# A change to a kernel

A Trainium2 kernel in raw Bass. Each change is traced through the code before it is run; then its result is given, and at the end why.

## The inputs

From the reference program:

~~~python
D_MODEL = 1024
BATCH = 1
SEQ = 512
DEPTH = 2
N_MIXERS = 2
N_GDN_LAYERS = (DEPTH + N_MIXERS - 1) // N_MIXERS
N_MLA_LAYERS = DEPTH // N_MIXERS
GDN_HEADS = 8
GDN_HEAD_DIM = 128
GDN_KEY_DIM = GDN_HEADS * GDN_HEAD_DIM
GDN_VALUE_DIM = GDN_HEADS * GDN_HEAD_DIM
GDN_CONV = 4
GDN_CHUNK = 64
GDN_IN = 2 * GDN_KEY_DIM + 2 * GDN_VALUE_DIM + 2 * GDN_HEADS
MLA_HEADS = 8
MLA_NOPE = 128
MLA_ROPE = 64
MLA_V = 128
MLA_Q_RANK = 384
MLA_KV_RANK = 256
MLA_IN = MLA_Q_RANK + MLA_KV_RANK + MLA_ROPE
ROPE_THETA = 10000.0
Q_BLOCK = 128
D_FF = ((8 * D_MODEL + 3 * 256 - 1) // (3 * 256)) * 256
N_MOD = 6
EPS = 1e-6
CHUNK = 64
MEM_LEN = 256
NEG_INF = -1e30
A_Q_HEADS = 8
A_KV_HEADS = 2
A_HEAD_DIM = 64
A_WINDOW = 128
A_WIN_CHUNKS = A_WINDOW // CHUNK
A_WIDTH = A_Q_HEADS * A_HEAD_DIM
B_HEADS = 4
B_KEY_DIM = 128
B_VAL_DIM = 128
B_WIDTH = B_HEADS * B_VAL_DIM
ROT_BASE = 10000.0
C_WIDTH = D_MODEL
C_CONV = 3
X_HEADS = 4
X_HEAD_DIM = D_MODEL // X_HEADS
ODD_IN = 4 * C_WIDTH
def setup_inputs(seed=0):
    out = dict(first_inputs(seed))
    for name, value in second_inputs(seed + 1).items():
        if name != "x":
            out[name + "_2"] = value
    return out
def setup_inputs(seed=0):
    import zlib
    import numpy as np
    out = dict(_drawn_inputs(seed))
    spreads = {}
    factors = {'gdn_norm_g': 3.212,
     'mla_q_norm_g': 8.0,
     'mla_kv_norm_g': 6.393,
     'e_norm_2': 5.453,
     'e_sink_2': 64.0,
     'o_norm_2': 17.451,
     'o_conv_b_2': 64.0,
     'c_norm_2': 8.0,
     'c_mem_norm_2': 8.0,
     'final_norm_2': 29.912}
    for name, (base, spread) in spreads.items():
        noise = np.random.default_rng([zlib.crc32(name.encode()), seed]).standard_normal(out[name].shape)
        drawn = base * np.exp(spread * noise) if base else spread * noise
        out[name] = __import__('jax').numpy.asarray(drawn.astype(out[name].dtype))
    for name, factor in factors.items():
        out[name] = (out[name] * factor).astype(out[name].dtype)
    return out
~~~

## The kernel

This version passes the check below. Parts that the changes do not touch are left out, as marked.

~~~python
from contextlib import ExitStack, contextmanager
import numpy as np
import concourse.bass as bass
from concourse import mybir
ALU = mybir.AluOpType
ACT = mybir.ActivationFunctionType
AX_X = mybir.AxisListType.X
F32 = mybir.dt.float32
F32R = mybir.dt.float32r
I32 = mybir.dt.int32
P = 128
T = 512
TT = T // P
# ... lines 14 to 24 left out
HALF = 64
TABLES = ["ident", "ones", "upto", "decay_neg", "strict", "causal_neg", "band_neg0", "band_neg1"]
HALF_TABLES = ["ident64"] + [f"level{n}" for n in range(6)]
def tables():
# ... lines 29 to 49 left out
    ang = (inv[:, None] * np.arange(T, dtype=f)[None, :]).astype(f).astype(np.float64)
# ... lines 51 to 73 left out
SLAB0, USE0 = {}, {}
_s = _u = 0
for _name, _n in PLAN:
    SLAB0[_name], USE0[_name] = _s, _u
# ... lines 78 to 88 left out
TWO_PI = 2 * np.pi
# ... lines 90 to 96 left out
class Own:
    def __init__(self, eng, sem):
        self.eng, self.sem, self.base, self.off, self.n = eng, sem, 0, 0, 0
    def __call__(self, ins):
        ins.then_inc(self.sem, 1)
        self.n += 1
        return self.n
    def settle(self, n=None):
        self.eng.wait_ge(self.sem, self.off + self.base + (self.n if n is None else n))
# ... lines 106 to 115 left out
def build(nc, a, out):
    ctx = ExitStack()
    with ctx:
        def sb(name, shape, dt=F32):
            return ctx.enter_context(nc.sbuf_tensor(name, shape, dt))
        def sem(name):
            return ctx.enter_context(nc.semaphore(name))
# ... lines 123 to 132 left out
        WIDE = sb("WIDE", [P, 8, T])
        adaw = [WIDE[:, 4 * n:4 * n + 4].rearrange("p (r a) t -> p r (a t)", r=ADA_ROWS) for n in range(2)]
        cbc = sb("cbc", [P, D])
        A = sb("A", [P, 18, T])
        sq = sb("sq", [P, 2, T])
        tb = sb("tb", [P, 2, T])
        yt = sb("yt", [P, T])
# ... lines 140 to 167 left out
        S = sb("S", [P, 2, P])
# ... lines 169 to 172 left out
        banks = [ctx.enter_context(nc.psum_tensor(f"bank{n}", [P, T], F32)) for n in range(3)]
        B34 = ctx.enter_context(nc.psum_tensor("bank34", [P, 2, T], F32))
        B56 = ctx.enter_context(nc.psum_tensor("bank56", [P, 2, T], F32))
        B7 = ctx.enter_context(nc.psum_tensor("bank7", [P, T], F32))
        acc, SS, B3, B4, B5, B6 = banks[:2], banks[2], B34[:, 0], B34[:, 1], B56[:, 0], B56[:, 1]
# ... lines 178 to 180 left out
        rope_cos, rope_sin, kr = A[:, 16], A[:, 17], A[:, 5]
        qn, qr, kn = (A[:, 0:2], WIDE[:, 2:4]), (A[:, 2], WIDE[:, 4]), (A[:, 3:5], WIDE[:, 5:7])
        vt = tuple(v.rearrange("p a (b c) -> p (a b) c", c=2 * P) for v in (A[:, 6:8], WIDE[:, 0:2]))
        l_prob = (A[:, 8:10], A[:, 10:12])
        l_pT = tuple(v.rearrange("p a c -> p (a c)") for v in (A[:, 12:14], A[:, 14:16]))
        def latent_use(i, item):
            n = 7 * i + item
            return n % 2, USE0["mla"] // 2 + n // 2
# ... lines 189 to 199 left out
        slab_done = sem("slab_done")
        taken = [sem(f"taken{n}") for n in range(2)]
# ... lines 202 to 217 left out
        l_sc, l_nm, l_exp, l_pn, l_tr, l_pt, l_pv = (
            sem(n) for n in ("l_sc", "l_nm", "l_exp", "l_pn", "l_tr", "l_pt", "l_pv"))
# ... lines 220 to 351 left out
        def _(pool):
            def split(s, n):
                raw, high, low = stage[s % 2], wH[s % WSLOTS], wL[s % WSLOTS]
                pool.wait_ge(w_loaded[s % 2], (s // 2 + 1) * 16)
                if s >= WSLOTS:
                    pool.wait_ge(slab_done, s - WSLOTS + 1)
                pool.tensor_scalar(high[:, 0:n], raw[:, 0:n], 1.0, 0.0, ALU.mult, ALU.add).then_inc(w_high, 1)
# ... lines 359 to 373 left out
        def _(pe):
            pe.sem_inc(tr_ready, 2)
            pe.sem_inc(pv_done, 2)
            def free(b, uses):
                pe.wait_ge(taken[b], uses + 1)
# ... lines 379 to 388 left out
            def slab(s, slot, uses, xh, xl, kc=KD, n=T):
                pe.wait_ge(w_split, s + 1)
                free(slot, uses)
                product(acc[slot], s, xh, xl, kc, n).then_inc(slab_done, 1)
            def pair_chunks(s, uses, chunks):
                for c in chunks:
# ... lines 395 to 402 left out
                    if k == KD - 1:
                        mm.then_inc(slab_done, 1)
            def first_pair(which, s, uses, sums=None):
# ... lines 406 to 408 left out
                for k in range(KD):
# ... lines 410 to 412 left out
                    for j in range(2):
# ... lines 414 to 417 left out
                        if k == KD - 1:
                            mm.then_inc(slab_done, 1)
            def turn_over(bank, tiles, width=P):
                for n, tile in enumerate(tiles):
                    mm = pe.transpose(bank[:, n * width:(n + 1) * width], tile, ident)
                return mm
# ... lines 424 to 427 left out
            def final_squares():
                pe.wait_ge(fsq_summed, 6)
                pe.matmul(B7[:], ones, tb[:, 1, :], start=True, stop=False)
                pe.wait_ge(fsq_ready, KD)
                pe.matmul(B7[:], ones, tb[:, 0, :], start=False, stop=True).then_inc(fss_done, 1)
# ... lines 433 to 437 left out
            def out_turn(k):
# ... lines 439 to 441 left out
                turn_over((B4, B5)[k % 2], [A[:, k, t * P:(t + 1) * P] for t in range(TT)]).then_inc(turned, 1)
# ... lines 443 to 449 left out
            def residual(name, xh, xl, kc, ready, count, r=None, behind=None):
                s0, u0 = SLAB0[name], USE0[name]
                def turn(i, first=False):
                    for j in range(2):
                        if first and j == 0:
                            pe.wait_ge(w_split, s0 + 1)
                            free(0, u0 // 2)
                            for k in range(kc):
                                pe.wait_ge(ready, count - kc + k + 1)
                                h, l = (w[:, k, :] for w in halves(s0, kc))
                                pe.matmul(acc[0][:], h, xh[:, k, :], start=k == 0, stop=False)
                                pe.matmul(acc[0][:], h, xl[:, k, :], start=False, stop=False)
                                mm = pe.matmul(acc[0][:], l, xh[:, k, :], start=False, stop=k == kc - 1)
                            mm.then_inc(slab_done, 1)
# ... lines 464 to 484 left out
            def ffn(f, r):
                for part, (k0, n) in enumerate(PARTS):
                    name = f"f{f}{part}up"
                    s0, u0 = SLAB0[name], USE0[name]
                    for i in range(n):
                        if i == 0 and part == 0:
# ... lines 491 to 494 left out
                        if f == 1 and part == 0 and 3 <= i < 7:
                            memory(0, i - 3)
                    residual(f"f{f}{part}down", uH, uL, n, u_ready, FK * f + k0 + n, r if part == 2 and f == 0 else None)
# ... lines 498 to 504 left out
            for k in range(KD):
                if k >= 2:
                    pe.wait_ge(x_ready, k - 1)
                turn_over((B4, B5)[k % 2], [xtok[:, t, k * P:(k + 1) * P] for t in range(TT)]).then_inc(turned, 1)
# ... lines 509 to 516 left out
            mm.then_inc(slab_done, 2)
# ... lines 518 to 545 left out
            def head(i, ahead):
# ... lines 547 to 558 left out
                for t in range(TT):
                    c = slice(t * P, (t + 1) * P)
# ... lines 561 to 566 left out
                for t in range(TT):
                    c = slice(t * P, (t + 1) * P)
                    mm = pe.matmul(B4[:, c], k_[:, c], q[:, c], start=True, stop=True)
                mm.then_inc(g["gram"], 1)
                turn_over(B7, [k_[:, t * P:(t + 1) * P] for t in range(TT)]).then_inc(g["ktr"], 1)
# ... lines 572 to 575 left out
                for n in range(1, 6):
# ... lines 577 to 579 left out
                    if n == 2:
                        if i:
                            pe.wait_ge(yt_ready, i)
                        turn_over(B6, [vraw[:, t * P:(t + 1) * P] for t in range(TT)]).then_inc(g["vtr"], 1)
# ... lines 584 to 600 left out
                for t in range(TT):
                    c = slice(t * P, (t + 1) * P)
# ... lines 603 to 606 left out
                for t in range(TT):
                    c = slice(t * P, (t + 1) * P)
# ... lines 609 to 645 left out
            def latent(i, steps):
                s = SLAB0["mla"] + i * 3
                for c in steps:
                    item, k = divmod(c, 3) if c < 9 else (3 + (c - 9) // 2, (c - 9) % 2)
                    b, uses = latent_use(i, item)
                    if k == 0:
                        if item in (0, 2, 3):
                            pe.wait_ge(w_split, s + max(item - 1, 0) + 1)
                        free(b, uses)
                    if item < 3:
                        at = P * item if item < 2 else 0
                        h, l = (w[:, k, at:at + P] for w in halves(s + item // 2, 3, 256 if item < 2 else P))
                        pe.matmul(acc[b][:], h, cqH[:, k, :], start=k == 0, stop=False)
                        pe.matmul(acc[b][:], h, cqL[:, k, :], start=False, stop=False)
                        mm = pe.matmul(acc[b][:], l, cqH[:, k, :], start=False, stop=k == 2)
                    elif item < 5:
                        at = P * (item - 3)
                        h, l = (w[:, k, at:at + P] for w in halves(s + 2, 2, 512))
                        pe.matmul(acc[b][:], h, ckH[:, k, :], start=k == 0, stop=False)
                        pe.matmul(acc[b][:], h, ckL[:, k, :], start=False, stop=False)
                        mm = pe.matmul(acc[b][:], l, ckH[:, k, :], start=False, stop=k == 1)
                    else:
                        t = 2 * (item - 5) + k
                        rows, o = slice(t * P, (t + 1) * P), acc[b][:, k * 2 * P:(k + 1) * 2 * P]
# ... lines 670 to 674 left out
                    if k == (2 if item < 3 else 1):
                        mm.then_inc(slab_done if item in (1, 2, 6) else m["part"], 1)
            def out_step(name, n, k, ready):
# ... lines 678 to 683 left out
                for j in range(2):
                    h, l = (w[:, k, :] for w in halves(s + j))
                    pe.matmul(acc[j][:], h, yH[:, k, :], start=n == 0, stop=False)
                    pe.matmul(acc[j][:], h, yL[:, k, :], start=False, stop=False)
                    mm = pe.matmul(acc[j][:], l, yH[:, k, :], start=False, stop=n == KD - 1)
                    if n == KD - 1:
                        mm.then_inc(slab_done, 1)
# ... lines 691 to 694 left out
            def latent_scores(u):
                i, t = divmod(u, TT)
                c, n = slice(t * P, (t + 1) * P), (t + 1) * P
                if t == 0:
                    pe.wait_ge(m["q"], i + 1)
                    for item in (1, 3, 4):
                        b, uses = latent_use(i, item)
                        free(b, uses + 1)
                if u:
                    pe.wait_ge(l_exp, u)
                for hh in range(2):
                    pe.matmul(B34[:, hh, 0:n], qn[i % 2][:, hh, c], kn[i % 2][:, hh, 0:n], start=True, stop=False)
                for hh in range(2):
                    half = slice(64 * hh, 64 * hh + 64)
                    mm = pe.matmul(B34[:, hh, 0:n], qr[i % 2][half, c], kr[half, 0:n], start=False, stop=True)
# ... lines 710 to 734 stand in the diff
                    u = i * TT + t
                    latent_scores(u)
                    for part in range(2):
                        if i < 3:
# ... lines 739 to 745 stand in the diff
                        if u:
                            (latent_turn, latent_values)[part](u - 1)
            first_pair("mix1", SLAB0["mla_in"], USE0["mla_in"] // 2)
            for j in range(2, 6):
                slab(SLAB0["mla_in"] + j, j % 2, (USE0["mla_in"] + j) // 2, hH, hL)
                if j == 3:
                    latent_squares(range(3))
            latent_squares(range(3, 5))
            pe.wait_ge(m["clo"], 3)
            latent(0, range(9))
# ... lines 756 to 768 left out
            def attend(base, units, score, widths, pv, fill=None):
                for u in range(units + 2):
# ... lines 771 to 773 left out
                    if 1 <= u <= units:
# ... lines 775 to 780 left out
                        turn_over((B5, B6)[w % 2], [Pb[:, t * P:(t + 1) * P] for t in range(widths[w])]).then_inc(tr_ready, 1)
# ... lines 782 to 790 left out
            turn_over(B7, [A[:, 1, t * P:(t + 1) * P] for t in range(TT)]).then_inc(m["kvt"], 1)
            pair_chunks(SLAB0["e_a0"], USE0["e_a0"] // 2, range(2 * KD))
            def window_scores(u):
                i, t = divmod(u, TT)
                c, keys = slice(t * P, (t + 1) * P), slice(max(t - 1, 0) * P, (t + 1) * P)
                if t == 0:
                    pe.wait_ge(m["g"], 4)
                    pe.wait_ge(taken[0], e_slab(i - 1, 0)[1] + 2)
                if u:
                    pe.wait_ge(e_nm, u)
                for hh in range(2):
                    half = slice(64 * hh, 64 * hh + 64)
                    mm = pe.matmul(B34[:, hh, 0:keys.stop - keys.start], e_q[i % 2][half, c], e_k[i // 2][half, keys],
                                   start=True, stop=True)
                mm.then_inc(e_sc, 1)
            def window_turn(u):
# ... lines 807 to 811 left out
                turn_over(B5, [Pb[:, hh, b * P:(b + 1) * P] for hh in range(2) for b in range(n)]).then_inc(e_tr, 1)
            def window_values(u):
                i, t = divmod(u, TT)
                c, n = slice(t * P, (t + 1) * P), min(t, 1) + 1
# ... lines 816 to 820 left out
                for b in range(n):
                    for hh in range(2):
                        at = (t - n + 1 + b) * P + 64 * (i // 2)
                        mm = pe.matmul(B7[64 * hh:64 * hh + 64, c], e_v[:, at:at + 64],
                                       A[:, PT[u % 2], (hh * n + b) * P:(hh * n + b + 1) * P], start=b == 0, stop=b == n - 1)
                mm.then_inc(e_pv, 1)
            def ret_turn(j):
                pe.wait_ge(taken[0], r_slab(j, 2)[1] + 2)
                if j:
                    pe.wait_ge(r_ors, j)
                turn_over(SS, [r_v[:, t * P:(t + 1) * P] for t in range(TT)]).then_inc(r_vt, 1)
# ... lines 832 to 848 left out
            def e_window(i):
# ... lines 850 to 854 left out
                for t in range(TT):
# ... lines 856 to 868 left out
                    if i:
                        if t == 1:
                            ret_scores(j, 2)
                        elif t == 2:
                            ret_values(j, 2)
                        elif t == 3:
# ... lines 875 to 878 left out
                    elif i and t == 1:
                        ret_values(j, 1)
                    elif t == 3:
# ... lines 882 to 963 left out
        def _(act):
# ... lines 965 to 990 left out
            def residual(name, r, gain=None, final=None, out=False):
                u0 = USE0[name] // 2
                act.wait_ge(ss_done, SS0[r])
                for k in range(KD):
                    act.wait_ge(taken[k % 2], u0 + k // 2 + 2)
                    if gain is not None:
                        act.activation(hH[:, k, :], xT[:, k, :], ACT.Copy, scale=gain[:, k:k + 1]).then_inc(hh_ready, 1)
                    if out:
                        act.activation(A[:, k], xT[:, k, :], ACT.Copy, scale=col["final2"][:, k:k + 1]).then_inc(f_norm, 1)
# ... lines 1000 to 1002 left out
                    if final is not None:
                        if k >= 2:
                            act.wait_ge(fsq_summed, k - 1)
                        act.activation(tb[:, 0 if k else 1, :], xT[:, k, :], ACT.Square, scale=final[:, k:k + 1]).then_inc(fsq_ready, 1)
                    if out and k:
                        out_chunk(k - 1)
            def out_chunk(k):
                act.wait_ge(turned, 9 + k + 1)
                act.activation(otok[:, :, k * P:(k + 1) * P], (B4, B5)[k % 2][:].rearrange("p (t c) -> p t c", c=P),
                               ACT.Copy).then_inc(turned_out, 1)
            def high_y(n, chunk, src=None):
                if src is None:
                    act.wait_ge(yt_ready, n - YT_SKIP[0] + 1)
                    src = yt[:]
                act.activation(yH[:, chunk, :], src, ACT.Copy).then_inc(yh_ready, 1)
            YT_SKIP = [0]
            def copy_sum(b, s, out, func=ACT.Copy, n=T, wait=slab_done):
                if func == ACT.Silu:
                    act.preload_act_table_set(SILU)
                act.wait_ge(wait, s + 1)
                act.activation(out, acc[b][:, 0:n], func).then_inc(taken[b], 1)
# ... lines 1024 to 1026 left out
            def memory_rows(r):
# ... lines 1028 to 1035 left out
                for t in range(2):
                    ins = act.activation(mtok[:, t], mtok[:, t], ACT.Copy, scale=mss[:, 2 + t:3 + t])
                ins.then_inc(m["mem"], 1)
            def memory_high(r, n):
                act.wait_ge(x_memp, r * 4 + n + 1)
                for k in range(2):
                    f = 2 * n + k
                    act.activation(memH[:, f], (B3, B7)[n % 2][:, k * MEM:(k + 1) * MEM], ACT.Copy,
                                   scale=col[f"cm{r}"][:, f:f + 1]).then_inc(x_memhi, 1)
            def ffn(f, r):
                for part, (k0, n) in enumerate(PARTS):
                    s0, u0 = SLAB0[f"f{f}{part}up"], USE0[f"f{f}{part}up"] // 2
                    for i in range(n):
# ... lines 1049 to 1055 stand in the diff
                        if f == 1 and part == 0 and i == 1:
                            memory_rows(0)
                        if f == 1 and part == 0 and 3 <= i < 7:
                            memory_high(0, i - 3)
                residual(f"f{f}2down", r, *((gain2, col["final"]) if f else ()))
            act.wait_ge(c_in, 16)
            act.activation(cbc[:], cbc[:], ACT.Silu).then_inc(m["c"], 1)
            for k in range(KD):
                act.wait_ge(turned, k + 2)
                act.activation(xT[:, k, :], (B4, B5)[k % 2][:], ACT.Copy).then_inc(x_ready, 1)
# ... lines 1066 to 1085 left out
            def head_sum(i, j):
                row, b = (q, k_, vraw)[j], j % 2
                act.wait_ge(slab_done, SLAB0["gdn"] + i * 4 + j + 1)
                act.activation(pads[:, j, 3:3 + T], acc[b][:], ACT.Copy)
                if i:
                    act.wait_ge(*((g["qd"], i), (g["ktr"], i), (g["vtr"], i))[j])
                act.activation(row, acc[b][:], ACT.Copy, scale=cw[:, j * 8 + i, 3:4]).then_inc(taken[b], 1)
# ... lines 1093 to 1099 left out
            def head_rnorms(i):
                for j, (bank, times) in enumerate(((B3, 1.0), (B7, P ** -0.5))):
                    inv_sqrt(g["ss"], i * 2 + j + 1, tb[:, j, :], bank[:], 1.0, times, load=False).then_inc(g["rn"], 1)
            def head_gate(i):
                copy_sum(1, SLAB0["gdn"] + i * 4 + 3, gs[i % 2])
# ... lines 1105 to 1113 left out
            def head(i, ahead):
# ... lines 1115 to 1118 left out
                act.wait_ge(taken[1], USE0["gdn"] // 2 + i * 2 + 3)
# ... lines 1120 to 1123 left out
                act.activation(wT, B3[:], ACT.Copy, scale=-1.0).then_inc(g["wt"], 1)
                for t in range(TT):
                    c = slice(t * P, (t + 1) * P)
                    act.wait_ge(g["v_ps"], i * 4 + t + 1)
                    act.activation(vn[:, c], B4[:, c], ACT.Copy).then_inc(g["vn"], 1)
                    if ahead:
# ... lines 1130 to 1132 left out
                        elif t == 1:
                            head_square(i + 1, 0)
                        elif t == 2:
# ... lines 1136 to 1164 left out
            def latent_in(j):
                copy_sum(j % 2, SLAB0["mla_in"] + j, A[:, 11 + j])
                act.wait_ge(taken[j % 2], (USE0["mla_in"] + j) // 2 + 2)
                act.activation(A[:, 6 + j], A[:, 11 + j], ACT.Square).then_inc(m["sq"], 1)
            def latent_high(js):
                for j in js:
                    act.wait_ge(m["c"], j + 2)
                    act.activation(cqH[:, j, :] if j < 3 else ckH[:, j - 3, :], A[:, j], ACT.Copy).then_inc(m["chi"], 1)
            for j in range(4):
                latent_in(j)
            inv_sqrt(m["ss"], 3, tb[:, 0, :], B3[:], 1.0 / 384).then_inc(m["rs"], 1)
            latent_high(range(3))
            latent_in(4)
            inv_sqrt(m["ss"], 5, tb[:, 1, :], B4[:], 1.0 / 256, load=False).then_inc(m["rs"], 1)
            latent_high(range(3, 5))
            def attend(base, units, scale, widths, pt=None):
                for u in range(units + 1):
# ... lines 1182 to 1187 left out
                    if u >= 1:
                        w = u - 1
                        act.wait_ge(tr_ready, base + w + 3)
                        n = widths[w] * P
                        if pt is None:
                            act.wait_ge(pv_done, base + w + 1)
                            act.activation(A[:, PT[w % 2], 0:n], (B5, B6)[w % 2][:, 0:n], ACT.Copy).then_inc(pt_ready, 1)
                        else:
                            act.activation(pt(w), (B5, B6)[w % 2][:, 0:n].rearrange("p (b c) -> p b c", c=P),
                                           ACT.Copy).then_inc(pt_ready, 1)
            def latent_out(i, item):
# ... lines 1199 to 1232 stand in the diff
                latent_exp(u)
                if i:
                    latent_copy(u - 1)
                    latent_y(i - 1)
                if i < 3:
                    latent_out(i + 1, 0)
                latent_exp(u + 1)
                latent_copy(u)
# ... lines 1241 to 1246 stand in the diff
                    latent_out(i + 1, 4)
                latent_exp(u + 3)
                latent_copy(u + 2)
                if i < 3:
                    latent_out(i + 1, 5)
                    latent_out(i + 1, 6)
            latent_copy(4 * TT - 1)
            latent_y(3)
            YT_SKIP[0] = 8
            residual("mla_out", 3)
# ... lines 1257 to 1263 left out
            act.activation(A[:, 2], B7[:], ACT.Copy).then_inc(m["vtok"], 1)
            act.wait_ge(taken[0], USE0["e_kv"] // 2 + 2)
            for grp in range(2):
                for half in range(2):
                    act.activation(e_k[grp][64 * half:64 * half + 64], A[64 * grp:64 * grp + 64, 0], ACT.Copy).then_inc(m["g"], 1)
            def window_exp(u):
# ... lines 1270 to 1272 left out
                for hh in range(2):
                    act.activation(Pb[:, hh, 0:n], Pb[:, hh, 0:n], ACT.Exp, bias=enm[:, b, hh:hh + 1],
                                   accum_out=ers[:, b, hh:hh + 1])
                act.activation(esk[:, b], esk[:, b], ACT.Exp).then_inc(e_exp, 1)
            def window_copy(u):
# ... lines 1278 to 1281 left out
                act.activation(A[:, PT[u % 2], 0:n], B5[:, 0:n], ACT.Copy).then_inc(e_pt, 1)
            def window_silu(i):
                act.wait_ge(taken[1], e_slab(i - 1, 1)[1] + 2)
                act.activation(e_g[i % 2], e_g[i % 2], ACT.Silu).then_inc(e_sil, 1)
            def ret_silu(j):
                act.wait_ge(taken[1], r_slab(j, 3)[1] + 2)
                act.activation(r_g[j % 2], r_g[j % 2], ACT.Silu).then_inc(r_sil, 1)
            def ret_norm(j):
                act.wait_ge(r_pv, j * 4 + 4)
                act.activation(sq[:, 0, :], B6[:], ACT.Square).then_inc(r_osq, 1)
                inv_sqrt(r_oss, j + 1, tb[:, 1, :], SS[:], 1.0 / P, load=False).then_inc(r_ors, 1)
                high_y(17 + 2 * j, 4 + j)
            def e_window(i):
# ... lines 1295 to 1316 left out
                if i < 4:
                    act.wait_ge(r_vt, i + 1)
                    act.activation(r_tok, SS[:], ACT.Copy).then_inc(r_vtok, 1)
# ... lines 1320 to 1323 left out
            def cross(r):
                def keys(s):
                    for c in range(2):
                        copy_sum(c, s + c, A[:, 2, c * MEM:(c + 1) * MEM], n=MEM)
# ... lines 1328 to 1361 left out
            for t in (0, 1):
                act.activation(otok[:, t], otok[:, t], ACT.Copy, scale=mss[:, t:t + 1]).then_inc(scaled_out[t], 1)
        @block.vector
        def _(dve):
            own = Own(dve, dve_own)
            for b in range(2):
                dve.sem_inc(taken[b], 1)
# ... lines 1369 to 1374 left out
            def ada_sum(n, rows=range(ADA_ROWS)):
                if 0 in rows:
                    dve.wait_ge(ada_loaded[n % 2], (n // 2 + 1) * 16)
                for row in rows:
                    at, w = n * ADA_ROWS + row, adaw[n % 2][:, row]
                    ins = dve.tensor_tensor_reduce(out=w, in0=w, in1=cbc[:], scale=1.0, scalar=vec[:, at:at + 1], op0=ALU.mult,
                                                   op1=ALU.add, accum_out=modT[:, at:at + 1])
                if ADA_ROWS - 1 in rows:
                    ins.then_inc(ada_summed, 1)
            def gain_of(n, gain, at):
                dve.wait_ge(ada_summed, (at + 8) // ADA_ROWS)
                own(dve.scalar_tensor_tensor(out=gainA[:, n], in0=modT[:, at:at + 8], scalar=1.0, in1=gain,
                                             op0=ALU.add, op1=ALU.mult))
            def norm(which, gain, shift):
# ... lines 1389 to 1394 left out
                def low(k, j):
                    dve.wait_ge(hh_ready, 8 * n + k + 1)
                    dve.scalar_tensor_tensor(out=hL[:, k, :], in0=tn[j][:], scalar=shift[:, k:k + 1],
                                             in1=hH[:, k, :].bitcast(F32), op0=ALU.add, op1=ALU.subtract).then_inc(h_ready, 1)
# ... lines 1399 to 1408 left out
            def residual(name, gate, r=None, gain=None, norm=None, final=False):
                s0, u0 = SLAB0[name], USE0[name]
                def add_square(k):
                    if r is not None and 1 <= k < KD - 1:
# ... lines 1413 to 1415 left out
                        dve.tensor_tensor(sq[:, 1, :], sq[:, 1, :], sq[:, 0, :], ALU.add).then_inc(sq_summed, 1)
                def add_final(k):
                    if final and 1 <= k < KD - 1:
# ... lines 1419 to 1421 left out
                        dve.tensor_tensor(tb[:, 1, :], tb[:, 1, :], tb[:, 0, :], ALU.add).then_inc(fsq_summed, 1)
                for k in range(KD):
                    dve.wait_ge(slab_done, s0 + k + 1)
                    dve.scalar_tensor_tensor(out=xT[:, k, :], in0=acc[k % 2][:], scalar=gate[:, k:k + 1], in1=xT[:, k, :],
                                             op0=ALU.mult, op1=ALU.add).then_inc(taken[k % 2], 1)
# ... lines 1427 to 1434 left out
            def scaled(b, s, out, by=late):
                dve.wait_ge(slab_done, s + 1)
                return dve.tensor_tensor(out, acc[b][:], by, ALU.mult)
            def low_y(n, chunk, src=None):
                dve.wait_ge(yh_ready, n + 1)
                dve.tensor_tensor(yL[:, chunk, :], yt[:] if src is None else src, yH[:, chunk, :].bitcast(F32),
                                  ALU.subtract).then_inc(y_ready, 1)
                dve.wait_ge(y_ready, n + 1)
            def memory_low(r, n):
                dve.wait_ge(x_memhi, r * 8 + 2 * n + 2)
                for k in range(2):
                    f = 2 * n + k
                    dve.scalar_tensor_tensor(out=memL[:, f], in0=(B3, B7)[n % 2][:, k * MEM:(k + 1) * MEM],
# ... lines 1448 to 1479 stand in the diff
                    s0, u0 = SLAB0[f"f{f}{part}up"], USE0[f"f{f}{part}up"] // 2
                    for i in range(n):
                        if f == 0:
                            for group in range(ADA_EDGE[k0 + i], ADA_EDGE[k0 + i + 1]):
                                ada_sum(group)
                        done = FK * f + k0 + i + 1
                        dve.wait_ge(taken[0], u0 + i + 2)
                        dve.wait_ge(slab_done, s0 + i * 2 + 2)
                        dve.tensor_tensor(A[:, 1], acc[1][:], A[:, 0], ALU.mult).then_inc(taken[1], 1)
# ... lines 1489 to 1497 stand in the diff
                            memory_low(0, i - 3)
                    if part == 0:
                        dve.wait_ge(ada_summed, ADA_LAYER * (1 + f))
                    last = ((2 + 2 * f,) + ((gain2, "e", True) if f else ())) if part == 2 else ()
                    residual(f"f{f}{part}down", modT[:, 48 * f + 40:48 * f + 48], *last)
            own(dve.memset(zeros8[:], 0.0))
            own(dve.memset(ones8[:], 1.0))
            dve.wait_ge(turned, 1)
            dve.tensor_copy(vec[:, 0:VEC_ROWS], B3[:, 0:VEC_ROWS]).then_inc(vec_ready, 1)
# ... lines 1507 to 1514 left out
            dve.wait_ge(slab_done, 2)
# ... lines 1516 to 1518 left out
            own(dve.tensor_tensor(tmp8[:, 1], ab[:, :, 0:8], bc8[:, 1, :].unsqueeze(1).broadcast_to((P, TT, 8)), ALU.add))
# ... lines 1520 to 1524 left out
            own(dve.tensor_scalar(tok[:, 1], tmp8[:, 0], 1.0, None, ALU.add))
# ... lines 1526 to 1528 left out
            own(dve.scalar_tensor_tensor(out=tmp8[:, 1], in0=tmp8[:, 1], scalar=0.0, in1=tmp8[:, 3], op0=ALU.max, op1=ALU.add))
# ... lines 1530 to 1550 left out
            def conv(i, j, taps):
                row = (q, k_, vraw)[j]
                if 2 in taps:
                    dve.wait_ge(taken[j % 2], USE0["gdn"] // 2 + i * 2 + j // 2 + 2)
                for tap in taps:
                    own.settle()
                    ins = dve.scalar_tensor_tensor(out=row, in0=pads[:, j, tap:tap + T], scalar=cw[:, j * 8 + i, tap:tap + 1],
                                                   in1=row, op0=ALU.mult, op1=ALU.add)
                    own(ins) if tap else ins.then_inc(g["conv"], 1)
            def head_start(i):
                dve.wait_ge(g["rows"], i + 1)
                for t in range(TT):
                    c = slice(t * P, (t + 1) * P)
                    ins = dve.scalar_tensor_tensor(out=dec[:, c], in0=SS[:, c], scalar=tok[:, 0, t, i:i + 1], in1=table("decay_neg"),
                                                   op0=ALU.subtract, op1=ALU.add)
                ins.then_inc(g["dec"], 1)
                dve.wait_ge(g["rn"], i * 2 + 1)
                own(dve.tensor_tensor(k_, k_, tb[:, 0, :], ALU.mult))
# ... lines 1569 to 1571 left out
                dve.tensor_tensor(q, q, tb[:, 1, :], ALU.mult).then_inc(g["qn"], 1)
# ... lines 1573 to 1581 left out
            def head(i, ahead):
# ... lines 1583 to 1586 left out
                for b in range(2):
                    r = slice(HALF * b, HALF * b + HALF)
# ... lines 1589 to 1607 left out
                def between(n):
# ... lines 1609 to 1611 left out
                    elif n == 2:
                        dve.tensor_tensor(E, E, q, ALU.mult).then_inc(g["qd"], 1)
                    elif n == 3:
                        dve.wait_ge(g["vtr"], i + 1)
                        kv_scaled(v, B6, 1).then_inc(g["v"], 1)
                    elif n == 4 and ahead:
                        conv(i + 1, 0, (2, 1))
                    elif n == 5 and ahead:
                        conv(i + 1, 1, (2,))
                def below(n):
                    if n == 1:
                        own(kv_scaled(kdec, B7, 3))
                    elif n == 4 and ahead:
                        conv(i + 1, 0, (0,))
                    elif n == 5 and ahead:
                        conv(i + 1, 1, (1,))
                for n in range(1, 6):
# ... lines 1629 to 1632 left out
                    rows = slice(0, P if n < 5 else HALF)
# ... lines 1634 to 1640 left out
                    else:
                        for b in range(2):
                            r = slice(HALF * b, HALF * b + HALF)
                            ins = own(dve.tensor_tensor(tiles(XT)[r, :, r], halves(XTs)[r], halves(B5[:, 0:TT * HALF])[r], ALU.subtract))
# ... lines 1645 to 1654 left out
                for t in range(TT - 1):
                    c = slice(t * P, (t + 1) * P)
                    dve.wait_ge(g["s_ps"], i * 3 + t + 1)
                    if t == 0:
                        ins = dve.tensor_copy(S[:, 1, :], B5[:, c])
                    else:
                        dve.wait_ge(g["s"], i * 3 + t)
                        ins = dve.scalar_tensor_tensor(out=S[:, (t + 1) % 2, :], in0=S[:, t % 2, :], scalar=gl[:, t:t + 1],
                                                       in1=B5[:, c], op0=ALU.mult, op1=ALU.add)
                    ins.then_inc(g["s"], 1)
# ... lines 1665 to 1687 left out
            def rotate(out, turned_part, bank, cos, sin, width, done):
                own(dve.tensor_tensor(out, bank[:], cos, ALU.mult))
                for p0 in range(0, P, width):
                    to = p0 + width if p0 // width % 2 == 0 else p0 - width
                    ins = dve.tensor_tensor(turned_part[to:to + width, :], bank[p0:p0 + width, :], sin[p0:p0 + width, :], ALU.mult)
                done(ins)
            def latent_low(js):
                for j in js:
                    dve.wait_ge(m["rs"], 1 if j < 3 else 2)
                    gain = col["q_norm"][:, j:j + 1] if j < 3 else col["kv_norm"][:, j - 3:j - 2]
                    dve.scalar_tensor_tensor(out=A[:, j], in0=A[:, 11 + j], scalar=gain, in1=tb[:, int(j >= 3), :],
                                             op0=ALU.mult, op1=ALU.mult).then_inc(m["c"], 1)
                for j in js:
                    dve.wait_ge(m["c"], j + 2)
                    dve.wait_ge(m["chi"], j + 1)
                    high, low = (cqH[:, j, :], cqL[:, j, :]) if j < 3 else (ckH[:, j - 3, :], ckL[:, j - 3, :])
                    dve.tensor_tensor(low, A[:, j], high.bitcast(F32), ALU.subtract).then_inc(m["clo"], 1)
            latent_low(range(3))
            dve.wait_ge(slab_done, SLAB0["mla_in"] + 6)
            rotate(kr, yt[:], acc[1], rope_cos, rope_sin, 32, lambda ins: ins.then_inc(taken[1], 1))
            own.settle()
            dve.wait_ge(taken[1], USE0["mla_in"] // 2 + 4)
            own(dve.tensor_tensor(kr, kr, yt[:], ALU.add))
# ... lines 1711 to 1723 stand in the diff
                n, own_keys = (t + 1) * P, B34[:, :, t * P:(t + 1) * P]
                dve.wait_ge(l_sc, u + 1)
                own(dve.tensor_tensor(own_keys, own_keys, table("causal_neg").unsqueeze(1).broadcast_to((P, 2, P)), ALU.add))
                own.settle()
                own(dve.reduce_max(emx[:, b], B34[:, :, 0:n], AX_X))
                own.settle()
                dve.tensor_scalar(enm[:, b], emx[:, b], -(128 + 64) ** -0.5, None, ALU.mult).then_inc(l_nm, 1)
            def latent_scale(u):
                b, n = u % 2, (u % TT + 1) * P
                Pb = l_prob[b][:, :, 0:n]
                dve.wait_ge(l_exp, u + 1)
                own(dve.reciprocal(ers[:, b], ers[:, b]))
# ... lines 1736 to 1751 stand in the diff
            for hh in range(2):
                low_y(14 + hh, 6 + hh, (B7, SS)[hh][:])
            residual("mla_out", modT[:, 64:72], 3)
            norm("ffn1", gainA[:, 3], modT[:, 72:80])
            ffn(1)
            def attend(base, units, scale, widths):
                for u in range(units + 1):
                    if u < units:
                        b = slice(u % 2, u % 2 + 1)
                        dve.wait_ge(sc_ready, base + u + 1)
# ... lines 1762 to 1764 left out
                    if u >= 1:
                        w = u - 1
                        b, n = slice(w % 2, w % 2 + 1), widths[w] * P
# ... lines 1768 to 1780 left out
            for b in range(2):
                scaled(b, SLAB0["e_kv"] + b, A[:, b]).then_inc(taken[b], 1)
            own(dve.tensor_scalar(bc8[:, 1, :], bc8[:, 2, :], -1.0, None, ALU.mult))
            def evacuate(slab_use, b, out):
                scaled(b, slab_use[0], out).then_inc(taken[b], 1)
# ... lines 1786 to 1789 left out
            def window_max(u):
# ... lines 1791 to 1796 left out
                own(dve.scalar_tensor_tensor(out=Pb, in0=B34[:, :, 0:n], scalar=64 ** -0.5, in1=mask, op0=ALU.mult, op1=ALU.add))
# ... lines 1798 to 1803 left out
                dve.tensor_tensor(esk[:, b], bc8[:, 2, 2 * i:2 * i + 2], enm[:, b], ALU.add).then_inc(e_nm, 1)
            def window_scale(u):
# ... lines 1806 to 1808 left out
                own(dve.tensor_tensor(ers[:, b], ers[:, b], esk[:, b], ALU.add))
# ... lines 1810 to 1813 left out
            def window_y(i):
                dve.wait_ge(e_pv, i * TT + TT)
                dve.wait_ge(e_sil, i + 1)
                dve.tensor_tensor(yt[:], B7[:], e_g[i % 2], ALU.mult).then_inc(yt_ready, 1)
            def ret_rotate(i, j):
                s, u = r_slab(i, j)
                dve.wait_ge(slab_done, s + 1)
                rotate((r_q[i % 2], r_k)[j], tb[:, 0, :], acc[j], WIDE[:, 2], WIDE[:, 3], 64, lambda ins: ins.then_inc(taken[j], 1))
            def ret_rotated(i, j):
                out = (r_q[i % 2], r_k)[j]
                own.settle()
                dve.wait_ge(taken[j], r_slab(i, j)[1] + 2)
                dve.tensor_tensor(out, out, tb[:, 0, :], ALU.add).then_inc(r_qk, 1)
# ... lines 1827 to 1833 left out
            def ret_y(j):
                dve.wait_ge(r_ors, j + 1)
                dve.wait_ge(r_sil, j + 1)
                own(dve.tensor_tensor(yt[:], B6[:], tb[:, 1, :], ALU.mult))
                own.settle()
                dve.tensor_tensor(yt[:], yt[:], r_g[j % 2], ALU.mult).then_inc(yt_ready, 1)
# ... lines 1840 to 1902 left out
            def cross(r):
                def values(s):
                    for c in range(2):
                        dve.wait_ge(slab_done, s + c + 1)
                        dve.tensor_copy(A[:, 4, c * MEM:(c + 1) * MEM], acc[c][:, 0:MEM]).then_inc(taken[c], 1)
                def queries(s):
                    for c in range(2):
                        scaled(c, s + c, A[:, c]).then_inc(taken[c], 1)
# ... lines 1911 to 1931 left out
            for i in range(0, 8):
                u = USE0["o"] // 2 + i * 2
                scaled(0, SLAB0["o"] + i * 4, A[:, 0]).then_inc(taken[0], 1)
                scaled(1, SLAB0["o"] + i * 4 + 1, A[:, 1], late2).then_inc(taken[1], 1)
                dve.wait_ge(taken[1], u + 2)
                dve.wait_ge(slab_done, SLAB0["o"] + i * 4 + 3)
                dve.tensor_tensor(pads[:, 0, 2:2 + T], acc[0][:], A[:, 1], ALU.mult).then_inc(taken[0], 1)
                scaled(1, SLAB0["o"] + i * 4 + 3, A[:, 2]).then_inc(taken[1], 1)
                dve.wait_ge(taken[1], u + 3)
                dve.sem_inc(pre_silu, 1)
                dve.wait_ge(taken[0], u + 3)
                own(dve.tensor_scalar(A[:, 4], pads[:, 0, 2:2 + T], col["conv_w2"][:, i:i + 1],
                                      col["conv_b"][:, i:i + 1], ALU.mult, ALU.add))
                for tap in (1, 0):
                    own.settle()
                    own(dve.scalar_tensor_tensor(out=A[:, 4], in0=pads[:, 0, tap:tap + T], scalar=col[f"conv_w{tap}"][:, i:i + 1],
                                                 in1=A[:, 4], op0=ALU.mult, op1=ALU.add))
# ... lines 1949 to 1952 left out
                dve.tensor_tensor(yt[:], A[:, 4], A[:, 2], ALU.mult).then_inc(yt_ready, 1)
# ... lines 1954 to 1962 left out
def pieces_of(x, bits=8, n=4):
    out = []
    for _ in range(n):
        scale = 2.0 ** (bits - 1 - np.floor(np.log2(x)))
        out.append(float(np.floor(x * scale) / scale))
        x -= out[-1]
    return out + [float(np.float32(x))]
# ... lines 1970 to 2010 left out
~~~

## The check

Each version is built for the chip and then run in the instruction-level simulator with its race detector on. The run must end, and the outputs must be finite and agree with the reference within bounds. A version can fail by a data race, a semaphore race, a deadlock, NaN or inf, wrong values, a read of memory that it has not written, or a refusal by the build. The simulator fills memory that was never written with NaN and refuses most reads of bytes that still belong to an earlier tile. The race detector takes semaphore waits and drains, with what follows from them, as order. Queue order serves between TensorE's matmuls and transposes, except in the row-tile case below; on another engine it does not order a compute instruction's write after an earlier compute instruction's read, whatever the distance. It also counts as data races, when nothing orders them, two engines on one PSUM bank and 32-partition quadrant, reads included; two matmuls from different row tiles of one tiling mode into one bank and quadrant; and two Pool instructions in which different Q7 cores both read or both write the same 16 partitions, the cores being counted from each operand's start partition. A wait on an engine's compute instruction covers its earlier compute instructions. Most reads of SBUF or PSUM bytes last written under another tensor's name are refused, padding included.

## Change 1, to the kernel above

~~~diff
--- before.py
+++ after.py
@@ -710,25 +710,27 @@
                 mm.then_inc(l_sc, 1)
             def latent_turn(u):
                 n = u % TT + 1
+                flat = B56[:].rearrange("p a c -> p (a c)")
                 pe.wait_ge(l_pn, u + 1)
                 if u:
-                    pe.wait_ge(l_pt, u)
-                turn_over(B56[:].rearrange("p a c -> p (a c)"), [l_prob[u % 2][:, hh, b * P:(b + 1) * P]
-                                                                 for hh in range(2) for b in range(n)]).then_inc(l_tr, 1)
+                    pe.wait_ge(l_pt, 2 * u)
+                for hh in range(2):
+                    turn_over(flat[:, hh * n * P:(hh + 1) * n * P],
+                              [l_prob[u % 2][:, hh, b * P:(b + 1) * P] for b in range(n)]).then_inc(l_tr, 1)
             def latent_values(u):
                 i, t = divmod(u, TT)
                 c, n = slice(t * P, (t + 1) * P), t + 1
-                pe.wait_ge(l_pt, u + 1)
                 if t == 0:
                     for item in (5, 6):
                         b, uses = latent_use(i, item)
                         free(b, uses + 1)
                     pe.wait_ge(y_ready, 8 + 2 * i)
                 for hh in range(2):
+                    pe.wait_ge(l_pt, 2 * u + hh + 1)
                     for b in range(n):
                         mm = pe.matmul((B7, SS)[hh][:, c], vt[i % 2][:, b, hh * P:(hh + 1) * P],
                                        l_pT[u % 2][:, (hh * n + b) * P:(hh * n + b + 1) * P], start=b == 0, stop=b == n - 1)
-                mm.then_inc(l_pv, 1)
+                    mm.then_inc(l_pv, 1)
             def latent_pair(i):
                 at = 0
                 for t in range(TT):
@@ -739,7 +741,7 @@
                             n = ((2, 0), (3, 2), (3, 2), (3, 2))[t][part]
                             latent(i + 1, range(at, at + n))
                         else:
-                            n = ((0, 0), (1, 0), (1, 0), (1, 1))[t][part]
+                            n = ((0, 1), (0, 1), (0, 1), (0, 1))[t][part]
                             for k in range(at, at + n):
                                 out_step("mla_out", k, k, 8 + k + 1)
                         at += n
@@ -1049,7 +1051,7 @@
                         copy_sum(0, s0 + i * 2, A[:, 0], ACT.Silu)
                         act.wait_ge(taken[1], u0 + i + 2)
                         act.activation(uH[:, i, :], A[:, 1], ACT.Copy).then_inc(sil_ready, 1)
-                        if f == 0 and part == 2 and i == 0:
+                        if f == 0 and part == 2 and i == 4:
                             act.wait_ge(m["ang"], 2)
                             act.activation(rope_sin, A[:, 2], ACT.Sin).then_inc(m["sin"], 1)
                             act.activation(rope_cos, A[:, 3], ACT.Sin, scale=-1.0, bias=float(np.pi / 2)).then_inc(m["sin"], 1)
@@ -1199,34 +1201,41 @@
                 b, s = latent_use(i, item)[0], SLAB0["mla"] + i * 3
                 if item < 2:
                     out = qn[i % 2][:, item]
+                elif item == 2:
+                    out = yt[:]
                 elif item < 5:
                     out = kn[i % 2][:, item - 3]
                 else:
                     out = vt[i % 2][:, 2 * (item - 5):2 * (item - 4)].rearrange("p b c -> p (b c)")
-                if item in (1, 6):
-                    copy_sum(b, s + item // 3, out)
+                if item in (1, 2, 6):
+                    if item == 2 and i:
+                        act.wait_ge(m["q"], i)
+                    copy_sum(b, s + (0, 0, 1, 0, 0, 0, 2)[item], out)
                 else:
                     copy_sum(b, i * 4 + max(item - 2, 0), out, wait=m["part"])
             def latent_exp(u):
                 n = (u % TT + 1) * P
                 act.wait_ge(l_nm, u + 1)
                 if u >= 2:
-                    act.wait_ge(l_tr, u - 1)
+                    act.wait_ge(l_tr, 2 * u - 2)
                 for hh in range(2):
                     ins = act.activation(l_prob[u % 2][:, hh, 0:n], B34[:, hh, 0:n], ACT.Exp, scale=(128 + 64) ** -0.5,
                                          bias=enm[:, u % 2, hh:hh + 1], accum_out=ers[:, u % 2, hh:hh + 1])
                 ins.then_inc(l_exp, 1)
             def latent_copy(u):
-                n = 2 * (u % TT + 1) * P
-                act.wait_ge(l_tr, u + 1)
+                n = (u % TT + 1) * P
+                flat = B56[:].rearrange("p a c -> p (a c)")
                 if u >= 2:
-                    act.wait_ge(l_pv, u - 1)
-                act.activation(l_pT[u % 2][:, 0:n], B56[:].rearrange("p a c -> p (a c)")[:, 0:n], ACT.Copy).then_inc(l_pt, 1)
+                    act.wait_ge(l_pv, 2 * u - 2)
+                for hh in range(2):
+                    c = slice(hh * n, (hh + 1) * n)
+                    act.wait_ge(l_tr, 2 * u + hh + 1)
+                    act.activation(l_pT[u % 2][:, c], flat[:, c], ACT.Copy).then_inc(l_pt, 1)
             def latent_y(i):
-                act.wait_ge(l_pv, i * TT + TT)
                 for hh in range(2):
+                    act.wait_ge(l_pv, 2 * (i * TT + TT - 1) + hh + 1)
                     high_y(8, i * 2 + hh, (B7, SS)[hh][:])
-            for item in (0, 1, 3, 4, 5, 6):
+            for item in range(7):
                 latent_out(0, item)
             for i in range(0, 4):
                 u = i * TT
@@ -1241,6 +1250,8 @@
                 if i < 3:
                     latent_out(i + 1, 1)
                 latent_exp(u + 2)
+                if i < 3:
+                    latent_out(i + 1, 2)
                 latent_copy(u + 1)
                 if i < 3:
                     latent_out(i + 1, 3)
@@ -1448,32 +1459,26 @@
                                              scalar=col[f"cm{r}"][:, f:f + 1], in1=memH[:, f].bitcast(F32),
                                              op0=ALU.mult, op1=ALU.subtract).then_inc(x_memt, 1)
             def angle(n):
-                ang, turns, magic = A[:, 2], A[:, 3], 1.5 * 2 ** 23 * (8192.0 if n < 3 else 1.0)
-                pieces = pieces_of(TWO_PI)
-                def less(piece):
-                    own.settle()
-                    own(dve.scalar_tensor_tensor(out=ang, in0=turns, scalar=-piece, in1=ang, op0=ALU.mult, op1=ALU.add))
+                ang, turns, magic = A[:, 2], A[:, 3], 1.5 * 2 ** 23 * (8192.0 if n < 9 else 1.0)
+                own.settle()
                 if n == 0:
                     dve.wait_ge(wide_in, 16)
                     own(dve.tensor_copy(ang, A[:, 11].bitcast(I32)))
-                    own.settle()
+                elif n == 1:
                     own(dve.tensor_scalar(ang, ang, cols2[:, 0:1], None, ALU.mult))
-                elif n in (1, 3):
-                    own.settle()
+                elif n in (2, 9):
                     own(dve.tensor_scalar(turns, ang, float(1 / TWO_PI), magic, ALU.mult, ALU.add))
-                    own.settle()
+                elif n in (3, 10):
                     own(dve.tensor_scalar(turns, turns, magic, None, ALU.subtract))
-                    less(pieces[0])
-                elif n in (2, 4):
-                    for piece in pieces[1:]:
-                        less(piece)
-                elif n == 5:
-                    own.settle()
+                elif n < 16:
+                    piece = pieces_of(TWO_PI)[(n - 4) % 7]
+                    own(dve.scalar_tensor_tensor(out=ang, in0=turns, scalar=-piece, in1=ang, op0=ALU.mult, op1=ALU.add))
+                elif n == 16:
                     dve.tensor_scalar(ang, ang, 3.1415925, -3.1415925, ALU.min, ALU.max).then_inc(m["ang"], 1)
-                elif n == 6:
+                elif n == 17:
                     dve.wait_ge(m["ang"], 1)
                     own(dve.tensor_scalar(turns, ang, -1.0, None, ALU.mult))
-                    own.settle()
+                elif n == 18:
                     dve.tensor_tensor(turns, turns, ang, ALU.max).then_inc(m["ang"], 1)
             def ffn(f):
                 for part, (k0, n) in enumerate(PARTS):
@@ -1489,9 +1494,9 @@
                         dve.wait_ge(sil_ready, done)
                         dve.tensor_tensor(uL[:, i, :], A[:, 1], uH[:, i, :].bitcast(F32), ALU.subtract).then_inc(u_ready, 1)
                         dve.wait_ge(u_ready, done)
-                        if f == 0 and part == 1:
-                            angle(i)
-                        if f == 0 and part == 2 and i == 1:
+                        if f == 0 and 1 <= k0 + i < 20:
+                            angle(k0 + i - 1)
+                        if f == 0 and part == 2 and i == n - 1:
                             dve.wait_ge(m["sin"], 2)
                             own(dve.tensor_scalar(rope_sin, rope_sin, cols2[:, 1:2], None, ALU.mult))
                         if f == 1 and part == 0 and 3 <= i < 7:
@@ -1711,13 +1716,10 @@
             own.settle()
             latent_low(range(3, 5))
             def latent_rotate(i):
-                b = latent_use(i, 2)[0]
-                dve.wait_ge(slab_done, SLAB0["mla"] + i * 3 + 2)
-                rotate(qr[i % 2], tb[:, 0, :], acc[b], rope_cos, rope_sin, 32, lambda ins: ins.then_inc(taken[b], 1))
-            def latent_rotated(i):
                 b, uses = latent_use(i, 2)
-                own.settle()
                 dve.wait_ge(taken[b], uses + 2)
+                rotate(qr[i % 2], tb[:, 0, :], yt, rope_cos, rope_sin, 32, own)
+                own.settle()
                 dve.tensor_tensor(qr[i % 2], qr[i % 2], tb[:, 0, :], ALU.add).then_inc(m["q"], 1)
             def latent_max(u):
                 b, t = u % 2, u % TT
@@ -1736,16 +1738,13 @@
                 own.settle()
                 dve.tensor_tensor(Pb, Pb, ers[:, b].unsqueeze(2).broadcast_to((P, 2, n)), ALU.mult).then_inc(l_pn, 1)
             latent_rotate(0)
-            latent_rotated(0)
             for i in range(0, 4):
                 for t in range(TT):
                     u = i * TT + t
                     latent_max(u)
+                    latent_scale(u)
                     if t == 2 and i < 3:
                         latent_rotate(i + 1)
-                    latent_scale(u)
-                    if t == 2 and i < 3:
-                        latent_rotated(i + 1)
                     if t == 0 and i:
                         for hh in range(2):
                             low_y(8 + (i - 1) * 2 + hh, (i - 1) * 2 + hh, (B7, SS)[hh][:])
~~~

### Trace

1. The hunks, in order.
- PE `latent_turn`/`latent_values`: transposes into `flat` (B56) are split per `hh`. `l_tr`, `l_pt` and `l_pv` now count two per unit.
- PE `latent_pair`: the `out_step` schedule for i=3 moves to part 1 of each t.
- ACT `ffn`: the Sin pair moves from i==0 to i==4 of part 2 (A[:,2], A[:,3], A[:,16], A[:,17], `m["ang"]`, `m["sin"]`).
- ACT `latent_out`: item 2 copies `acc[b]` into `yt` and increments `taken[b]`. `latent_exp`, `latent_copy` and `latent_y` get doubled counts, with the copy done per `hh`.
- ACT loop: `latent_out(i + 1, 2)` is added after `latent_exp(u + 2)`.
- DVE `angle`: 7 steps become 19.
- DVE `ffn`: `angle(k0 + i - 1)` runs for 1 <= k0+i < 20, and the sin scaling moves to i == n-1.
- DVE `latent_rotate`: merged with `latent_rotated`, reads `yt`.
- DVE loop: the rotate comes after `latent_scale`.

2. Bank geometry of `flat`. B56 is [P, 2, T] fp32, so columns 0:512 are B5 (2 KiB per partition) and 512:1024 are B6. Head hh occupies columns hh·n·128 to (hh+1)·n·128, with n = t+1.
- t=0: hh0 0:128, hh1 128:256. Both lie in B5.
- t=1: hh0 0:256, hh1 256:512. Both lie in B5.
- t=2: hh0 0:384 in B5. hh1 384:768, of which 384:512 is in B5.
- t=3: hh0 0:512 in B5, hh1 512:1024 in B6. Only here are the heads in separate banks.
All accesses span 128 partitions, so all four quadrants are touched.

3. Is ACT's hh0 copy ordered against PE's hh1 transposes? PE at u=0 runs `pe.wait_ge(l_pn, u + 1)`, then the hh0 transpose with `.then_inc(l_tr, 1)` (l_tr=1). The hh1 transpose into flat[:,128:256] follows (l_tr=2) with no wait between the two.
ACT at u=0, hh=0 runs `act.wait_ge(l_tr, 2 * u + hh + 1)`, which is l_tr >= 1, and then reads `flat[:, 0:128]`. That wait covers the hh0 transpose and earlier PE instructions, not the later hh1 transpose.
In the other direction, PE's only wait on `l_pt` in `latent_turn` is `2 * u`, ahead of both heads and skipped at u=0. PE does not hold hh1 until the hh0 copy is done.

4. Could an earlier ACT wait already cover hh1 of the same unit? `latent_copy(0)` follows `latent_exp(0)`, `latent_out(1, 0)` and `latent_exp(1)`. On PE, u=1 runs `latent_scores(1)`, then part 0: `latent(1, range(2, 5))`, then `latent_turn(0)`.
- `latent_exp(1)` waits l_nm >= 2, which follows l_sc=2, issued before `latent_turn(0)`.
- `latent_out(1, 0)` waits on `m["part"]`, raised at step c=2, also before the turn.
- `act.wait_ge(l_tr, 2 * u - 2)` applies only from u=2 and names unit u-2.
No ACT wait reaches past the hh0 transpose. PE's write to B5 columns 128:256 and ACT's read of B5 columns 0:128 are unordered. The Trainium skill, "PSUM — Partial Sum Buffer", states that two engines on one bank and quadrant collide even at disjoint columns, and the check counts this as a data race. The old code had one increment after all transposes, which kept them apart.

5. Later trips show the same gap. At u=1, ACT waits l_tr >= 3 and reads 0:256 while hh1 writes 256:512. At u=6 (t=2), it waits l_tr >= 13 and reads 0:384 while hh1's first block writes 384:512. At u=15 the banks differ and there is no conflict. Twelve of the sixteen units carry the conflict.

6. The doubled counts elsewhere.
- Turn u waits l_pt >= 2u, so both copies of u-1 are done.
- Values (u, hh) wait l_pt >= 2u+hh+1, their own half of `l_pT`.
- Exp u waits l_tr >= 2u-2, both turns of u-2, freeing `l_prob[u % 2]`.
- Copy u waits l_pv >= 2u-2, both value groups of u-2.
- `latent_y(0)`: hh0 waits l_pv >= 7 and reads B7 while hh1 writes SS, a different bank. hh1 waits 8. For i=3 the waits are 31 and 32, and the final count is 32.
Each semaphore has one incrementing engine, and every target is reached.

7. `angle` runs ahead of this block, so it needs checking. D_FF is 2816, which is 22 chunks, and k0+i from 1 to 19 gives n = 0..18. Steps 4..8 use (n-4)%7 = 0..4, and steps 11..15 use 7..11 mod 7 = 0..4. `pieces_of` returns 5 entries. The magic constant is large for n=2,3 and small for n=9,10, matching the old rounds. `own.settle()` precedes each step, and n=17 waits `m["ang"]` >= 1 for the n=16 write. The arithmetic is unchanged.

8. Does the earlier start touch live data? `angle(0)` now runs in part 0 at i=1. It reads A[:,11] after `dve.wait_ge(wide_in, 16)` and writes A[:,2]. The printed `ffn` uses only A[:,0] and A[:,1]. The load behind `wide_in` and the last GDN users of A[:,2:4] are left out.

9. Sin placement. `PARTS` is left out. The old code called `angle(i)` for 0..6 in part 1, so part 1 has at least 7 chunks. With parts of 7 or 8 chunks, k0 of part 2 is 14 to 16.
- With k0=15, i=4 is chunk 19. DVE runs `angle(18)` at the end of that chunk, after `sil_ready`, which ACT raises before `act.wait_ge(m["ang"], 2)`. No cycle forms, and k0=16 is later still.
- With k0=14, ACT would block at chunk 18, ahead of chunk 19's Silu copy, which DVE needs before `angle(18)`.
The printed lines do not fix k0, so no hang is established.

10. The `yt` route. `latent_out(i, 2)` waits slab_done >= s+2, the value the old DVE code used. Item 1 keeps s+1 and item 6 keeps s+3. The `taken[b]` increment moves from DVE to ACT with the same count, and `dve.wait_ge(taken[b], uses + 2)` orders the read of `yt`.
- Overwriting `yt` for i >= 1 waits `m["q"]` >= i, raised after rotate i-1.
- For i=0, the earlier reader is `own(dve.tensor_tensor(kr, kr, yt[:], ALU.add))`. It precedes `latent_low(range(3, 5))`. ACT's `latent_high(range(3, 5))` waits `m["c"]` >= 5 and 6, raised by DVE in `latent_low(range(3, 5))`, after the kr add and its settle. That wait orders the write.

11. Operand legality in `rotate`. `bank[p0:...]` and `sin[p0:...]` are both SBUF now and both start at p0. `yt` and `cos` start at 0. The equal-start rule in the Trainium skill, "VectorE: DVE Perf Modes", is met. `yt[:]` indexes as before.

12. Schedules. The `out_step` for k=0..3 waits y_ready >= 9..12, produced by `low_y` for earlier heads, and moving it later adds no new wait. ACT's `latent_out(i + 1, 2)` needs PE step c=8, issued at t=2 part 0, after scores u+2 and before turn u+1. DVE's rotate follows `latent_scale(u + 2)`, and the `m["q"]` it waits behind was raised a pair earlier. No cycle appears.

13. Weighing. The B5 conflict of steps 3 to 5 lacks an order on every schedule and first arises at u=0 of the latent block. The possible hang in step 9 and the early A[:,2] write in step 8 would come sooner but rest on lines left out. The forecast is a data race: ACT reading bank B5 for hh0 while PE transposes hh1 into the same bank.

Verdict before the run: it fails with a data race (chance of passing: 4 in 100).

### Result

The version failed with a data race.

~~~text
PsumBankConflict: PSUM bank conflict (core 0): Activation READ(bank56) and the earlier PE WRITE(bank56) both use PSUM bank 5, partitions 0-31, and nothing orders them: the earlier instruction is PE instruction #4297 and engine Activation is only synchronized with PE instructions through #4296.
Prior Instruction I-7515 :  PE Matmult out=[dt.float32@bank56_set+128:[[1024, 128], [1, 128]]] in=[dt.float32@tab_set:[[1472, 128], [1, 128]], dt.float32@A_set+4608:[[9216, 128], [1, 128]]] start_tensor_calc=True stop_tensor_calc=True is_transpose=True tile_size=(128, 128) tile_position=(0, 0)  update:S[l_tr]++1
Current Instruction I-15248 : ACT Activation wait:S[l_tr]>=1 out=[dt.float32@A_set+6144:[[9216, 128], [1, 128]]] in=[dt.float32@bank56_set:[[1024, 128], [1, 128]], 0, 1, 0] func=ActivationFunctionType.Copy  update:S[l_pt]++1
~~~

## Trying a fix

Steps 2 to 5 found it: PE #4297, I-7515, is head 1's transpose at `bank56_set+128`, while ACT I-15248 waits `l_tr` >= 1, ordering it only through #4296. A repair must separate the heads' banks; waiting for both turns would undo the split.

~~~diff
--- before.py
+++ after.py
@@ -711,10 +711,9 @@
             def latent_turn(u):
                 n = u % TT + 1
-                flat = B56[:].rearrange("p a c -> p (a c)")
                 pe.wait_ge(l_pn, u + 1)
                 if u:
                     pe.wait_ge(l_pt, 2 * u)
                 for hh in range(2):
-                    turn_over(flat[:, hh * n * P:(hh + 1) * n * P],
+                    turn_over((B5, B6)[hh],
                               [l_prob[u % 2][:, hh, b * P:(b + 1) * P] for b in range(n)]).then_inc(l_tr, 1)
             def latent_values(u):
@@ -1225,5 +1224,4 @@
             def latent_copy(u):
                 n = (u % TT + 1) * P
-                flat = B56[:].rearrange("p a c -> p (a c)")
                 if u >= 2:
                     act.wait_ge(l_pv, 2 * u - 2)
@@ -1231,5 +1229,5 @@
                     c = slice(hh * n, (hh + 1) * n)
                     act.wait_ge(l_tr, 2 * u + hh + 1)
-                    act.activation(l_pT[u % 2][:, c], flat[:, c], ACT.Copy).then_inc(l_pt, 1)
+                    act.activation(l_pT[u % 2][:, c], (B5, B6)[hh][:, 0:n], ACT.Copy).then_inc(l_pt, 1)
             def latent_y(i):
                 for hh in range(2):
~~~

Each head needs at most 4 x 128 = 512 columns, exactly one bank. ACT copies head 0 from B5 while PE fills B6; the next turn waits for both copies, and `l_pT` keeps its layout. B6 is now written from unit 0, but `l_pn` follows ACT's `l_exp`, so earlier ACT and DVE readers are covered. No semaphore count changes. The early `angle` steps and the Sin placement rest on left-out lines and could hide a second fault, a modest risk. Chance of passing: 85 in 100.

The patched version passed the check.

The patched version passed, though not run on a chip. The patch cures the fault: each head has its own bank, and the split counts and per-head copies stay. No overlap is given up, and B6 is now used in every unit. "must separate the heads' banks" is too strong: a PE wait for `l_pt` >= 2u + 1 between the heads would order them too. "would undo the split" is too strong as well: an ACT wait for both turns gives up only head 0's copy during head 1's transposes, and the per-head copies and value products stay. The other hunks passed only together.

## Why change 1 failed

Two engines must not use one PSUM bank and quadrant at once, even at disjoint columns. The rule comes from the check and the Trainium skill, "PSUM — Partial Sum Buffer". Before the change the layout was just as packed, but a single `l_tr` increment after all of a unit's transposes held ACT back.

A chip would be harmed too where the two accesses overlap: that page reports `PSUM_COLLISION`, status 1004, and mostly wrong reads (not run on a chip).

The trace in hindsight. Step 4 decided it, on step 2's bank geometry.

Step 12's "moving it later" is false: k=0, 1, 2 move earlier, from part 0 of t=1, 2, 3 to part 1 of t=0, 1, 2; k=3 stays. Step 8's "uses only A[:,0] and A[:,1]" is false: ACT's `ffn` also reads `A[:, 2]` and `A[:, 3]` and writes `rope_sin` and `rope_cos`.

Step 9's "14 to 16" does not fit its own premise: three parts of 7 or 8 chunks that sum to 22 put k0 of part 2 at 14 or 15, and 16 would leave a part of 6. Steps 8 and 9 rested on left-out lines, and step 12 guessed `out_step`'s semaphore. The patched version keeps the `angle` and Sin placement, so neither the early `A[:, 2]` write nor the hang fails the check.

To carry over. When one PE completion increment over a PSUM region is split so that a reader can start earlier, map each piece's columns to 512-column fp32 banks for every loop width. Check that no piece still to be written shares a bank and quadrant with the piece being read, unless a wait holds that write until the read is done.
